# Hybrid block: SSD scan, gated delta rule scan, modulation, squared-ReLU MLP

A Trainium2 kernel in Tile, and a series of changes to it. Each change is traced through the code, then its result is given.

The kernel normalises and modulates 512 latent and 256 context tokens, then projects them item by item through double-buffered high and low weight halves, with convolutions in the pool `cv`. Keys, values, queries, gates and SSD inputs are parked in DRAM tiles. `inverse(b)` builds the chunk inverses for two heads in the pool `iv`, `scan(b)` runs the delta rule over six chunks in both directions in the pool `gd`, and `ssd()` handles sixteen SSD heads in pairs. The tail gathers all rows from `yD`, applies the output projection, and runs the MLP. Tile orders all of this by tracked reads and writes of tiles, and gives each tag its `bufs` slots.

## The inputs

The reference program's inputs, by name, type and shape:

~~~text
x: float32 [1, 512, 1024]
c: float32 [1, 1024]
ctx: float32 [1, 256, 1024]
c_ctx: float32 [1024]
w_mod: float32 [1, 1024, 6144]
b_mod: float32 [1, 6144]
norm1_g: float32 [1, 1024]
w_in: float32 [1, 1024, 6464]
ssd_conv_w: float32 [1, 5, 1280]
ssd_conv_b: float32 [1, 1280]
ssd_dt_bias: float32 [1, 2, 16]
ssd_A_log: float32 [1, 2, 16]
ssd_D: float32 [1, 16]
ssd_norm_g: float32 [1, 1024]
gdn_conv_w: float32 [1, 5, 3072]
gdn_dt_bias: float32 [1, 2, 8]
gdn_A_log: float32 [1, 2, 8]
gdn_norm_g: float32 [1, 128]
w_out: float32 [1, 2048, 1024]
norm2_g: float32 [1, 1024]
w_mlp1: float32 [1, 1024, 4096]
w_mlp2: float32 [1, 4096, 1024]
final_g: float32 [1024]
~~~

## The kernel

This version passes the check below. Parts that the changes do not touch are left out, as marked.

~~~python
from contextlib import ExitStack
import concourse.bass as bass
import concourse.tile as tile
from concourse import mybir
from concourse.masks import make_identity
from concourse._compat import with_exitstack
F32 = mybir.dt.float32
F32R = mybir.dt.float32r
AF = mybir.ActivationFunctionType
ALU = mybir.AluOpType
PSUM = bass.MemoryType.PSUM
DRAM = bass.MemoryType.DRAM
P = 128
DM = 1024
KB = DM // P
LAT = 512
CTX = 256
TOK = LAT + CTX
NCH = TOK // P
NLC = LAT // P
ROW = 64
FF = 4096
EPS = 1e-6
NEG = -1.0e30
C_Z, C_X, C_B, C_C, C_DT, C_Q, C_K, C_V, C_G, C_A, C_BE = (
    0, 1024, 2048, 2176, 2304, 2336, 3360, 4384, 5408, 6432, 6448)
FWD = [4, 5, 0, 1, 2, 3]
BWD = [5, 4, 3, 2, 1, 0]
# ... lines 29 to 34 left out
):
    nc = tc.nc
    ACT, DVE, POOL, PE, SP = nc.scalar, nc.vector, nc.gpsimd, nc.tensor, nc.sync
    if dbg is None:
        dbg = lambda name, ap: None
    def pool(name, bufs=1, side=None, space=None, rw=None):
        kw = {}
        if side:
            kw["side"] = side
        if space:
            kw["space"] = space
        if rw:
            kw["reuse_waits"] = rw
        st = ctx.enter_context(ExitStack())
        return st.enter_context(tc.tile_pool(name=name, bufs=bufs, **kw)), st.close
    def mm(o, lhsT, rhs, start=True, stop=True):
        PE.matmul(o, lhsT=lhsT, rhs=rhs, start=start, stop=stop)
    def tr(o, i, n=P):
        PE.transpose(o, i, ident[:n, :n])
    def act(o, i, f, **kw):
        ACT.activation(out=o, in_=i, func=f, **kw)
    def cast(o, i):
        act(o, i, AF.Copy)
    def stt(o, a, s, b, op0, op1, eng=None):
        (eng or DVE).scalar_tensor_tensor(out=o, in0=a, scalar=s, in1=b, op0=op0, op1=op1)
    def tt(o, a, b, op, eng=None):
        (eng or DVE).tensor_tensor(out=o, in0=a, in1=b, op=op)
    def ts(o, a, s1, op0, s2=None, op1=None):
        kw = {} if op1 is None else {"op1": op1}
        DVE.tensor_scalar(out=o, in0=a, scalar1=s1, scalar2=s2, op0=op0, **kw)
    def vcopy(o, i):
        DVE.tensor_copy(out=o, in_=i)
    def recip(o, i):
        DVE.reciprocal(out=o, in_=i)
    def dma(o, i):
        SP.dma_start(out=o, in_=i)
    def bcast(ap, shape):
        return ap.to_broadcast(shape)
    x2d = x[0]
    c2d = ctx_in[0]
    w_in2, w_out2, w_m1, w_m2, w_md = w_in[0], w_out[0], w_mlp1[0], w_mlp2[0], w_mod[0]
    cp, _ = pool("const")
    wp, _ = pool("wpipe")
    dp, _ = pool("dram", space=DRAM)
    mx, close_mx = pool("mx", bufs=2, space=PSUM)
    pj, close_pj = pool("proj", side="right", space=PSUM)
    m0, close_m0 = pool("m0", bufs=3, space=PSUM)
    hp, close_h = pool("hT", side="right", rw="tile")
    def mxt(shape, name, pl=None, tag="mx"):
        return (pl or mx).tile(shape, F32, tag=tag, name=name)
    ident = cp.tile([P, P], F32, name="ident")
    make_identity(nc, ident)
    triU = cp.tile([P, P], F32, name="triU")
    triL = cp.tile([P, P], F32, name="triL")
    ones = cp.tile([P, P], F32, name="ones")
    onesg = cp.tile([P, P], F32, name="onesg")
    epst = cp.tile([P, 2], F32, name="epst")
    POOL.memset(epst[:, 0:1], EPS)
    POOL.memset(epst[:, 1:2], 128.0 * EPS * EPS)
    eps_c = epst[:, 0:1]
    epq_c = epst[:, 1:2]
    for t_, pat, cm_ in ((triU, 1, -1), (triL, -1, 1)):
        POOL.memset(t_, 1.0)
        POOL.affine_select(out=t_, in_=t_, pattern=[[pat, P]], compare_op=ALU.is_ge, fill=0.0, base=0, channel_multiplier=cm_)
    POOL.memset(ones, 1.0)
    POOL.memset(onesg, 1.0 / 512)
    rowsD = dp.tile([64, TOK], F32, name="rowsD")
    yD = [dp.tile([2, P, LAT], F32, name=f"yD{kp}") for kp in range(8)]
    xcD = dp.tile([8, P, LAT], F32, name="xcD")
    rsD = dp.tile([2, LAT], F32, name="rsD")
    gD = dp.tile([4, DM], F32, name="gD")
    zD = dp.tile([8, P, LAT], F32, name="zD")
    kvD = dp.tile([8, 3, P, TOK], F32, name="kvD")
    qgD = dp.tile([8, 2, P, LAT], F32, name="qgD")
    mD = dp.tile([8, P, 2, LAT], F32, name="mD")
    invF = dp.tile([4, 2, P, 12 * P], F32, name="invF")
    blkD = dp.tile([4, 48, 1024], F32, name="blkD")
    invD = dp.tile([4, 2, 2, 48, 1024], F32, name="invD")
    sbD = dp.tile([4, P, TOK], F32, name="sbD")
    xkD = dp.tile([8, P, NCH, P], F32, name="xkD")
    vcol = cp.tile([P, 99], F32, name="vcol")
    scw = cp.tile([P, 50], F32, name="scw")
    gcw = cp.tile([P, 120], F32, name="gcw")
    hcb = cp.tile([P, 10], F32, name="hcb")
    sil = cp.tile([P, 2, KB], F32, name="sil")
    modc = cp.tile([P, 16, 2], F32, name="modc")
    Gc = cp.tile([P, KB, 2], F32, name="Gc")
    dcol = cp.tile([P, 8], F32, name="dcol")
    hggt = cp.tile([P, 1], F32, name="hggt")
    hgg = hggt[:, 0:1]
    hH = hp.tile([P, KB, TOK], F32R, name="hH")
    hL = hp.tile([P, KB, TOK], F32R, name="hL")
    V_B, V_N1, V_N2, V_SG, V_GG, V_CB = 0, 48, 56, 64, 72, 73
    class Weights:
        def __init__(self, order):
            self.order, self.st, self.hl = order, {}, {}
        def load(self, i):
            if i >= len(self.order) or i in self.st:
                return
            src, name = self.order[i]
            st = wp.tile([P, 1024], F32, tag="st", bufs=2, name=f"st_{name}")
            if callable(src):
                src(st)
            else:
                n = src.shape[1]
                dma(st.rearrange("p (k n) -> p k n", n=n), src.rearrange("(k p) n -> p k n", p=P))
            self.st[i] = st
        def split(self, i, half, leng=None):
            if i >= len(self.order):
                return
            self.load(i)
            name = self.order[i][1]
            if half == 0:
                self.hl[i] = (wp.tile([P, 1024], F32R, tag="wH", bufs=2, name=f"wH_{name}"),
                              wp.tile([P, 1024], F32R, tag="wL", bufs=2, name=f"wL_{name}"))
            H, L = self.hl[i]
            c_ = slice(512 * half, 512 * half + 512)
            cast(H[:, c_], self.st[i][:, c_])
            tt(L[:, c_], self.st[i][:, c_], H[:, c_].bitcast(F32), ALU.subtract, leng or POOL)
    def small_src(st):
        v = st.rearrange("p (k n) -> p k n", n=P)
        POOL.memset(st, 0.0)
        wv = w_in2.rearrange("(k p) n -> p k n", p=P)
        for d in range(2):
            dma(v[:, :, 32 * d:32 * d + 16], wv[:, :, C_DT + 16 * d:C_DT + 16 * d + 16])
            dma(v[:, :, 32 * d + 16:32 * d + 24], wv[:, :, C_A + 8 * d:C_A + 8 * d + 8])
        dma(v[:, :, 64:80], wv[:, :, C_BE:C_BE + 16])
    def wcols(c0):
        return w_in2[:, c0:c0 + P]
    s0, close_s0 = pool("stage0")
    wm = {i: s0.tile([P, KB, 512], F32, tag="wm", bufs=3, name=f"wm{i}") for i in (0, 2, 1, 3)}
    xs = s0.tile([P, 4, DM], F32, name="xs")
    cs = s0.tile([P, 2, DM], F32, name="cs")
    vrow = s0.tile([P, P], F32, name="vrow")
    crow = s0.tile([50, P], F32, name="crow")
    grow = s0.tile([120, P], F32, name="grow")
# ... lines 171 to 198 left out
    chalf = s0.tile([P, 16], F32, name="chalf")
    cth0 = s0.tile([P, 16], F32, name="cth0")
# ... lines 201 to 203 left out
    ss0 = s0.tile([P, 6], F32, name="ss0")
    rs0 = s0.tile([P, 6], F32, name="rs0")
    junk = s0.tile([P, DM], F32, name="junk")
    xT = s0.tile([P, KB, TOK], F32, name="xT")
    src6 = [xs[:, i, :] for i in range(4)] + [cs[:, i, :] for i in range(2)]
    def xnorm():
        for i in range(6):
            act(junk, src6[i], AF.Square, accum_out=ss0[:, i:i + 1])
        act(rs0, ss0, AF.Sqrt, scale=1.0 / DM, bias=eps_c)
        recip(rs0, rs0)
        for i in range(6):
            ts(src6[i], src6[i], rs0[:, i:i + 1], ALU.mult)
    def xtrans(k):
        pa = mxt([P, LAT], f"xtp{k}", m0)
        pb = mxt([P, CTX], f"xtq{k}", m0)
        for i in range(4):
            tr(pa[:, i * P:(i + 1) * P], xs[:, i, k * P:(k + 1) * P])
        for i in range(2):
            tr(pb[:, i * P:(i + 1) * P], cs[:, i, k * P:(k + 1) * P])
        cast(xT[:, k, 0:LAT], pa)
        vcopy(xT[:, k, LAT:], pb)
    def hmod(k):
        for (a, b, s) in ((0, LAT, 0), (LAT, TOK, 1)):
            ts(xT[:, k, a:b], xT[:, k, a:b], Gc[:, k, s:s + 1], ALU.mult, modc[:, k, s:s + 1], ALU.add)
        cast(hH[:, k, :], xT[:, k, :])
        tt(hL[:, k, :], xT[:, k, :], hH[:, k, :].bitcast(F32), ALU.subtract)
    def modrow(j):
        mp = mxt([2, 512], f"mp{j}", m0)
        for k in range(KB):
            mm(mp, sil[:, :, k], wm[j][:, k, :], k == 0, k == KB - 1)
        mrow = s0.tile([2, 512], F32, tag="mrow", bufs=2, name=f"mrow{j}")
        cast(mrow, mp)
        return mrow
    def modcol(j, mrow):
        mt = mxt([P, 4, 2], f"mt{j}", m0)
        for q in range(4):
            tr(mt[:, q, :], mrow[:, q * P:(q + 1) * P], 2)
        tt(modc[:, 4 * j:4 * j + 4, :], mt, bcast(vcol[:, V_B + 4 * j:V_B + 4 * j + 4].unsqueeze(2), [P, 4, 2]), ALU.add)
        if j >= 2:
            q0 = 4 * (j - 2)
            stt(Gc[:, q0:q0 + 4, :], modc[:, 8 + q0:12 + q0, :], 1.0,
                bcast(vcol[:, V_N1 + q0:V_N1 + q0 + 4].unsqueeze(2), [P, 4, 2]), ALU.add, ALU.mult)
# ... lines 246 to 263 left out
    sm = cp.tile([P, 4], F32, name="sm")
# ... lines 265 to 274 left out
    gcol = cp.tile([P, NCH, 64], F32, name="gcol")
    bc = cp.tile([P, NCH, 64], F32, name="bc")
    wst = cp.tile([P, NCH, 64], F32, name="wst")
    dec = cp.tile([P, NCH, 64], F32, name="dec")
    eg = cp.tile([P, NCH, 64], F32, name="eg")
    dcat = cp.tile([P, 5, 16], F32, name="dcat")
    r2 = cp.tile([P, 8, NCH], F32, name="r2")
    nr2 = cp.tile([P, 8, NCH], F32, name="nr2")
    nrin = cp.tile([P, 8, NCH], F32, name="nrin")
    nber = cp.tile([P, 8, 2, NCH], F32, name="nber")
# ... lines 285 to 287 left out
    def item(n_, i):
        c0 = {"k": C_K, "v": C_V, "q": C_Q, "g": C_G, "x": C_X, "z": C_Z}[n_]
        items.append((f"{n_}{i}", wcols(c0 + P * i), n_ in "kvx"))
# ... lines 291 to 301 left out
    W = Weights([(src, name) for name, src, _ in items])
# ... lines 303 to 308 left out
    def proj():
# ... lines 310 to 315 left out
        H, L = W.hl.pop(i)
        Hv = H.rearrange("p (k n) -> p k n", n=P)
        Lv = L.rearrange("p (k n) -> p k n", n=P)
        pl = pj.tile([P, LAT], F32, tag="pl", bufs=2, name=f"pl_{name}")
        pc = pj.tile([P, CTX], F32, tag="pc", bufs=1, name=f"pc_{name}") if cx else None
# ... lines 321 to 326 left out
    def upto(name):
        while pos[0] < len(items):
            last = items[pos[0]][0] == name
            proj()
            if last:
                break
    def conv(pl, pc, wc, bcol, outl, outc, name):
        y = cv.tile([P, TOK], F32, tag="cy", bufs=2, name=f"cy_{name}")
        th = cv.tile([P, TOK], F32, tag="cth", bufs=1, name=f"cth_{name}")
        kw = dict(scale=wc(2))
        if bcol is not None:
            kw["bias"] = bcol
        parts = [(pl, 0, LAT, outl, ROW)]
        if pc is not None:
            parts.append((pc, LAT, TOK, outc, CTX))
        for (ps, a, b, oo, rw) in parts:
            act(y[:, a:b], ps, AF.Identity, **kw)
            xv = ps.rearrange("p (r w) -> p r w", w=rw)
            yv = y[:, a:b].rearrange("p (r w) -> p r w", w=rw)
            for t in (0, 1, 3, 4):
                d = t - 2
                lo, hi = max(0, -d), rw - max(0, d)
                stt(yv[:, :, lo:hi], xv[:, :, lo + d:hi + d], wc(t), yv[:, :, lo:hi], ALU.mult, ALU.add)
            act(th[:, a:b], y[:, a:b], AF.Tanh)
            stt(oo, th[:, a:b], 1.0, y[:, a:b], ALU.add, ALU.mult)
    swc = lambda t: (lambda i: scw[:, 10 * i + t:10 * i + t + 1])
    gwc = lambda t: (lambda i: gcw[:, 24 * i + t:24 * i + t + 1])
    def split6(t0, t1, n):
        return t0[:, n * P:(n + 1) * P] if n < NLC else t1[:, (n - NLC) * P:(n - NLC + 1) * P]
    def chunks(ap):
        return ap.rearrange("p (n j) -> p n j", j=P)
    def post_sm(name, pl, pc):
        R = 80
        T = {n_: cv.tile([R, TOK], F32, tag=tg, bufs=2, name=n_)
# ... lines 361 to 379 left out
        gT = cv.tile([P, NCH, 64], F32, tag="w2", bufs=2, name="gT")
        lT = cv.tile([P, NCH, R], F32, tag="w2", bufs=2, name="lT")
# ... lines 382 to 405 left out
        for d in range(2):
            c_ = 32 * d
            tt(bc[:, :, c_:c_ + 16], lT[:, :, c_:c_ + 16], gcol[:, :, c_:c_ + 16], ALU.subtract)
            tt(bc[:, :, c_ + 16:c_ + 24], lT[:, :, 64 + 8 * d:72 + 8 * d], gcol[:, :, c_ + 16:c_ + 24], ALU.subtract)
        tt(wst, bc, tp_, ALU.add)
        act(wst, wst, AF.Exp)
        act(eg, gcol, AF.Exp)
# ... lines 413 to 415 left out
    def tokmajor(src, name):
        t0 = mxt([P, LAT], f"{name}t0")
        t1 = mxt([P, CTX], f"{name}t1")
        for n in range(NCH):
            tr(split6(t0, t1, n), src[:, n * P:(n + 1) * P])
        return t0, t1
    box_bc = {}
    def post_B(name, pl, pc):
        BT = cv.tile([P, TOK], F32, tag="BT", bufs=1, name="BT")
        box_bc["B"] = BT
        conv(pl, pc, swc(8), hcb[:, 8:9], BT[:, 0:LAT], BT[:, LAT:], "B")
        Bt_ = cv.tile([P, NCH, P], F32, tag="tokm", bufs=2, name="Btok")
        t0, t1 = tokmajor(BT, "B")
        cast(Bt_[:, 0:NLC, :], chunks(t0))
        vcopy(Bt_[:, NLC:, :], chunks(t1))
        dma(sbD[0], Bt_.rearrange("p n j -> p (n j)"))
    def post_C(name, pl, pc):
        CT = cv.tile([P, LAT], F32, tag="w2", bufs=2, name="CT")
        conv(pl, None, swc(9), hcb[:, 9:10], CT, None, "C")
        for g in range(2):
            q = slice(64 * g, 64 * g + 64)
            sp_ = mxt([P, NLC, P], f"Sp{g}")
            for n in range(NLC):
                mm(sp_[:, n, :], box_bc["B"][q, n * P:(n + 1) * P], CT[q, n * P:(n + 1) * P])
            ss = cv.tile([P, LAT], F32, tag="w2", bufs=2, name=f"Ss{g}")
            cast(ss, sp_.rearrange("p n i -> p (n i)"))
            dma(sbD[1 + g, :, 0:LAT], ss)
        dma(sbD[3, :, 0:LAT], CT)
    def post_x(name, pl, pc):
        ct = int(name[1:])
        xT_ = cv.tile([P, TOK], F32, tag="vT", bufs=2, name=f"xT{ct}")
        conv(pl, pc, swc(ct), hcb[:, ct:ct + 1], xT_[:, 0:LAT], xT_[:, LAT:], name)
        xt = cv.tile([P, NCH, P], F32, tag="tokm", bufs=2, name=f"xt{ct}")
        dma(xcD[ct], xT_[:, 0:LAT])
        t0, t1 = tokmajor(xT_, name)
        cast(xt[:, 0:NLC, :], chunks(t0))
        cast(xt[:, NLC:, :], chunks(t1))
        dma(xkD[ct], xt)
    kTs = {}
    def post_k(name, pl, pc):
        h = int(name[1:])
        kT = kTs[h] = cv.tile([P, TOK], F32, tag="kT", bufs=4, name=f"kT{h}")
        conv(pl, pc, gwc(8 + h), None, kT[:, 0:LAT], kT[:, LAT:], name)
        dma(kvD[h, 2], kT)
        kt = cv.tile([P, NCH, P], F32, tag="tokm", bufs=2, name=f"kt{h}")
        jk = cv.tile([P, P], F32, tag="jk", bufs=1, name=f"jk{h}")
        t0, t1 = tokmajor(kT, name)
        for n in range(NCH):
            act(jk, split6(t0, t1, n), AF.Square, accum_out=r2[:, h, n:n + 1])
        cast(kt[:, 0:NLC, :], chunks(t0))
        cast(kt[:, NLC:, :], chunks(t1))
        dma(kvD[h, 0], kt.rearrange("p n j -> p (n j)"))
        if h % 2 == 0:
            return
        hs = slice(h - 1, h + 1)
        ts(r2[:, hs, :], r2[:, hs, :], EPS, ALU.add)
        act(nrin[:, hs, :], r2[:, hs, :], AF.Sqrt)
        ts(nrin[:, hs, :], nrin[:, hs, :], -1.0, ALU.mult)
        recip(nr2[:, hs, :], r2[:, hs, :])
        ts(nr2[:, hs, :], nr2[:, hs, :], -1.0, ALU.mult)
        for h_ in (h - 1, h):
            for d in range(2):
                tt(nber[:, h_, d, :], wst[:, :, 32 * d + 16 + h_], nr2[:, h_, :], ALU.mult)
    def post_v(name, pl, pc):
        h = int(name[1:])
        vT = cv.tile([P, TOK], F32, tag="vT", bufs=2, name=f"vT{h}")
        conv(pl, pc, gwc(16 + h), None, vT[:, 0:LAT], vT[:, LAT:], name)
        vt = cv.tile([P, NCH, P], F32, tag="tokm", bufs=2, name=f"vt{h}")
        t0, t1 = tokmajor(vT, name)
        for n in range(NCH):
            act(vt[:, n, :], split6(t0, t1, n), AF.Copy, scale=nrin[:, h, n:n + 1])
        dma(kvD[h, 1], vt.rearrange("p n j -> p (n j)"))
    def post_q(name, pl, pc):
        h = int(name[1:])
        qT = cv.tile([P, LAT], F32, tag="w2", bufs=2, name=f"qT{h}")
        conv(pl, None, gwc(h), None, qT, None, name)
        dma(qgD[h, 0], qT)
    def gate(name, pl, dst):
        th = (zc if name[0] == "z" else cv).tile([P, LAT], F32, tag="w2", bufs=2, name=f"th_{name}")
        act(th, pl, AF.Tanh, scale=0.5)
        stt(th, th, 1.0, pl, ALU.add, ALU.mult)
        dma(dst, th)
# ... lines 498 to 500 left out
    def evac(o, i, eng):
        (cast if eng is ACT else vcopy)(o, i)
    def masked(rw, n):
        for d_, pat, cm_ in ((0, 1, -1), (1, -1, 1)):
            POOL.affine_select(out=rw[:, d_], in_=rw[:, d_], pattern=[[0, n], [pat, P]], compare_op=ALU.is_ge, fill=NEG,
                               base=0, channel_multiplier=cm_)
    iv, close_iv = pool("inv", rw="tile")
    ip, close_ip = pool("invp", space=PSUM, rw="tile")
    kqt = lambda shape, name: ip.tile(shape, F32, tag="kq", bufs=1, name=name)
    zzt = lambda shape, name: ip.tile(shape, F32, tag="zz", bufs=2, name=name)
    ND = iv.tile([112, 32, 32], F32, name="ND")
    YD = iv.tile([112, 32, 32], F32, name="YD")
    TD = iv.tile([112, 256], F32, name="TD")
    Yf = iv.tile([P, 12, P], F32, name="Yf")
    Yb = iv.tile([P, 12, P], F32, name="Yb")
    X = iv.tile([P, 12, 96], F32, name="X")
# ... lines 517 to 523 left out
    def inverse(b):
        hs = [2 * b, 2 * b + 1]
        At = iv.tile([P, 2, NCH, P], F32, tag="At", bufs=2, name=f"At{b}")
        for hh, h in enumerate(hs):
            rwL = iv.tile([P, 2, NLC, P], F32, tag="rwL", bufs=2, name=f"rwL{h}")
            rwC = iv.tile([P, 2, 2, P], F32, tag="rwC", bufs=2, name=f"rwC{h}")
            dma(rwL.rearrange("p d n i -> p d (n i)"), rowsV[16 + h, :, 0:LAT].partition_broadcast(P))
            dma(rwC.rearrange("p d n i -> p d (n i)"), rowsV[16 + h, :, LAT:TOK].partition_broadcast(P))
            qT = iv.tile([P, LAT], F32, tag="qT", bufs=2, name=f"qTr{h}")
# ... lines 533 to 572 left out
        def blk(v, d):
            return invD[b, v, d].rearrange("(c b) (j i) -> b j c i", b=4, i=32)
# ... lines 575 to 592 left out
        Z1 = iv.tile([P, 12, 32], F32, tag="Z", bufs=1, name=f"Z1_{b}")
# ... lines 594 to 610 left out
        Z2 = iv.tile([P, 12, 64], F32, tag="Z", bufs=1, name=f"Z2_{b}")
# ... lines 612 to 634 left out
    close_iv()
    gd, close_gd = pool("gdn", rw="tile")
    sx, close_sx = pool("scanp", bufs=3, space=PSUM, rw="tile")
    sxt = lambda shape, name: sx.tile(shape, F32, tag="sx", name=name)
    def scan_load(b):
        hs = [2 * b, 2 * b + 1]
        Y = [gd.tile([P, 12, P], F32, tag=f"Y{d}", bufs=1, name=f"Ys{b}_{d}") for d in range(2)]
        for d in range(2):
            dma(Y[d].rearrange("p c i -> p (c i)"), invF[b, d])
        kT = gd.tile([P, 2, TOK], F32, tag="kT", bufs=1, name=f"kTs{b}")
        kt = gd.tile([P, 2, NCH, P], F32, tag="kt", bufs=1, name=f"ktr{b}")
        vt = gd.tile([P, 2, NCH, P], F32, tag="vt", bufs=1, name=f"vtr{b}")
        M = gd.tile([P, 2, 2, NLC, P], F32, tag="M", bufs=1, name=f"M{b}")
        qT = gd.tile([P, 2, LAT], F32, tag="qT", bufs=1, name=f"qTs{b}")
        for hh, h in enumerate(hs):
            dma(vt[:, hh].rearrange("p n j -> p (n j)"), kvD[h, 1])
            dma(kT[:, hh], kvD[h, 2])
            dma(kt[:, hh].rearrange("p n j -> p (n j)"), kvD[h, 0])
        for hh, h in enumerate(hs):
            dma(M[:, hh].rearrange("p d n i -> p d (n i)"), mD[h])
            dma(qT[:, hh], qgD[h, 0])
        return Y, kT, kt, vt, M, qT
    def scan(b):
        hs = [2 * b, 2 * b + 1]
        Y, kT, kt, vt, M, qT = scan_load(b)
        oT = gd.tile([P, 2, NLC, P], F32, tag="oT", bufs=1, name=f"oT{b}")
        S = {}
        seen = set()
        chains = [(hh, h, d, (FWD, BWD)[d]) for hh, h in enumerate(hs) for d in range(2)]
        for s in range(6):
            rr, pps, vns, pvs = {}, {}, {}, {}
            for i, (hh, h, d, seq) in enumerate(chains):
                n = seq[s]
                if s == 0:
                    rr[i] = vt[:, hh, n, :]
                    continue
                ks = sxt([P, P], f"ks{h}_{d}_{s}")
                mm(ks, kT[:, hh, n * P:(n + 1) * P], S[i])
                rr[i] = gd.tile([P, P], F32, tag="r", bufs=4, name=f"r{h}_{d}_{s}")
                stt(rr[i], ks, eg[:, n, 32 * d + 16 + h:32 * d + 17 + h], vt[:, hh, n, :], ALU.mult, ALU.add)
            for i, (hh, h, d, seq) in enumerate(chains):
                n = seq[s]
                pp = sxt([P, P], f"pp{h}_{d}_{s}")
                mm(pp, Y[d][:, hh * NCH + n, :], rr[i])
                if s < 5:
                    vns[i] = gd.tile([P, P], F32, tag="vn", bufs=4, name=f"vn{h}_{d}_{s}")
                    act(vns[i], pp, AF.Copy, scale=nber[:, h, d, n:n + 1])
                if n < NLC:
                    pvs[i] = gd.tile([P, P], F32, tag="pv", bufs=4, name=f"pv{h}_{d}_{s}")
                    act(pvs[i], pp, AF.Copy, scale=nr2[:, h, n:n + 1])
            old = dict(S)
            if s < 5:
                for i, (hh, h, d, seq) in enumerate(chains):
                    n = seq[s]
                    up = sxt([P, P], f"up{h}_{d}_{s}")
                    mm(up, kt[:, hh, n, :], vns[i])
                    S[i] = gd.tile([P, P], F32, tag=f"S{i}", bufs=2, name=f"S{h}_{d}_{s}")
                    if s == 0:
                        cast(S[i], up)
                    else:
                        stt(S[i], old[i], dec[:, n, 32 * d + 16 + h:32 * d + 17 + h], up, ALU.mult, ALU.add)
            for i, (hh, h, d, seq) in enumerate(chains):
                n = seq[s]
                if n >= NLC:
                    continue
                op = sxt([P, 2, P], f"op{h}_{d}_{s}")
                mm(op[:, 1], qT[:, hh, n * P:(n + 1) * P], old[i])
                mm(op[:, 0], M[:, hh, d, n, :], pvs[i])
                od = oT[:, hh, n, :]
                if (hh, n) in seen:
                    tt(od, op[:, 0], od, ALU.add)
                else:
                    seen.add((hh, n))
                    cast(od, op[:, 0])
                stt(od, op[:, 1], eg[:, n, 32 * d + 16 + h:32 * d + 17 + h], od, ALU.mult, ALU.add)
            yield
        ss = gd.tile([P, 2, NLC], F32, tag="ss", bufs=2, name=f"ss{b}")
        qq = sxt([P, 2, NLC], f"qq{b}")
        for hh, h in enumerate(hs):
            q2 = qT[:, hh]
            tt(q2, q2, q2, ALU.mult, POOL)
            for n in range(NLC):
                jo = gd.tile([P, P], F32, tag="jo", bufs=1, name=f"jo{h}")
                act(jo, oT[:, hh, n, :], AF.Square, scale=float(128 ** -0.5), accum_out=ss[:, hh, n:n + 1])
                mm(qq[:, hh, n:n + 1], q2[:, n * P:(n + 1) * P], ones[:, 0:1])
        stt(ss, qq, 128.0 * EPS, ss, ALU.mult, ALU.add)
        act(ss, ss, AF.Sqrt, bias=epq_c)
        recip(ss, ss)
        for hh, h in enumerate(hs):
            for n in range(NLC):
                act(oT[:, hh, n, :], oT[:, hh, n, :], AF.Copy, scale=ss[:, hh, n:n + 1])
            sg = gd.tile([P, LAT], F32, tag="sg", bufs=2, name=f"sgr{h}")
            dma(sg, qgD[h, 1])
            yt = sxt([P, LAT], f"yt{h}")
            for n in range(NLC):
                tr(yt[:, n * P:(n + 1) * P], oT[:, hh, n, :])
            stt(sg, yt, hgg, sg, ALU.mult, ALU.mult)
            dma(yD[4 + b][hh], sg)
        yield
    md, close_md = pool("mods", side="right", rw="tile")
    def mods():
        for idx in range(2, 6):
            for hf in range(2):
                c0 = idx * DM + 512 * hf
                a = md.tile([P, 512], F32, tag="macc", bufs=1, name=f"macc{idx}_{hf}")
                br = md.tile([1, 512], F32, tag="br", bufs=1, name=f"br{idx}_{hf}")
                dma(br, b_mod[:, c0:c0 + 512])
                for k in range(KB):
                    w = md.tile([P, 512], F32, tag="mw", bufs=2, name=f"mw{idx}_{hf}_{k}")
                    dma(w, w_md[P * k:P * k + P, c0:c0 + 512])
                    if k == 0:
                        ts(a, w, sil[:, 0, 0:1], ALU.mult)
                    else:
                        stt(a, w, sil[:, 0, k:k + 1], a, ALU.mult, ALU.add)
                ps = mxt([1, 512], f"mrp{idx}_{hf}")
                mm(ps, ones[:, 0:1], a)
                tt(br, ps, br, ALU.add)
                dma(gD[idx - 2:idx - 1, 512 * hf:512 * hf + 512], br)
                yield
    MG = mods()
    for b in range(2):
        for _ in scan(b):
            next(MG, None)
        upto("x3" if b == 0 else "x7")
    for _ in MG:
        pass
    close_md()
    close_cv()
    zc, close_zc = pool("zc", side="right", rw="tile")
    sd, close_sd = pool("ssd", side="right", rw="tile")
    syt = lambda shape, name: mxt(shape, name)
    def ssd_consts():
        Bt = sd.tile([P, NCH, P], F32, name="Bt")
        Sg = sd.tile([P, 2, NLC, P], F32, name="Sg")
        CC = sd.tile([P, 2, LAT], F32, name="CC")
        dma(Bt.rearrange("p n j -> p (n j)"), sbD[0])
        for g in range(2):
            dma(Sg[:, g].rearrange("p n i -> p (n i)"), sbD[1 + g, :, 0:LAT])
            for dd in range(2):
                dma(CC[64 * dd:64 * dd + 64, g, :], sbD[3, 64 * g:64 * g + 64, 0:LAT])
        return Bt, Sg, CC
    def ssd():
        Bt, Sg, CC = ssd_consts()
        for ct in range(8):
            g, t = divmod(ct, 4)
            xt = sd.tile([P, NCH, P], F32, tag="xt", bufs=2, name=f"xtr{ct}")
            dma(xt, xkD[ct])
            sz = sd.tile([P, LAT], F32, tag="sz", bufs=2, name=f"szr{ct}")
            dma(sz, zD[ct])
            xr = sd.tile([P, LAT], F32, tag="xr", bufs=2, name=f"xr{ct}")
            dma(xr, xcD[ct])
            heads = []
            for hh in range(2):
                h = 2 * ct + hh
                rw = sd.tile([P, 2, NLC, P], F32, tag="rw", bufs=2, name=f"rw{h}")
                dma(rw.rearrange("p d n i -> p d (n i)"), rowsV[h, :, 0:LAT].partition_broadcast(P))
                er = sd.tile([P, LAT], F32, tag="er", bufs=2, name=f"er{h}")
                for dd in range(2):
                    dma(er[64 * dd:64 * dd + 64, :], rowsV[h, dd, 0:LAT].partition_broadcast(64))
                masked(rw, NLC)
                act(er, er, AF.Exp)
                for dd in range(2):
                    for n in range(NLC):
                        act(rw[:, dd, n, :], rw[:, dd, n, :], AF.Exp, bias=bc[:, n, 32 * dd + h:32 * dd + h + 1])
                tt(er, er, CC[:, g, :], ALU.mult)
                Mt = sd.tile([P, NLC, P], F32, tag="Mt", bufs=2, name=f"Mt{h}")
                tt(Mt, rw[:, 0], rw[:, 1], ALU.add)
                tt(Mt, Mt, Sg[:, g], ALU.mult)
                heads.append((Mt, er))
            xw = []
            for dd in range(2):
                x_ = sd.tile([P, NCH, 2, 64], F32, tag="xw", bufs=2, name=f"xw{ct}_{dd}")
                wv = bcast(wst[:, :, 32 * dd + 2 * ct:32 * dd + 2 * ct + 2].unsqueeze(3), [P, NCH, 2, 64])
                tt(x_, xt.rearrange("p n (h e) -> p n h e", e=64), wv, ALU.mult, POOL if dd else DVE)
                xw.append(x_)
            p0 = syt([P, 4, P], f"st0_{ct}")
            p1 = syt([P, P], f"st1_{ct}")
            sp = lambda s: p0[:, s] if s < 4 else p1
            for s in range(5):
                for dd, seq in ((0, FWD), (1, BWD)):
                    n = seq[s]
                    mm(sp(s)[64 * dd:64 * dd + 64, :], Bt[:, n, 64 * g:64 * g + 64], xw[dd][:, n].rearrange("p h e -> p (h e)"))
            hs_ = sd.tile([P, 5, P], F32, tag="hs", bufs=1, name=f"hs{ct}")
            HG = sd.tile([P, NLC, P], F32, tag="HG", bufs=2, name=f"HG{ct}")
            cast(hs_[:, 0], sp(0))
            for s in range(1, 5):
                for hh in range(2):
                    c_ = slice(64 * hh, 64 * hh + 64)
                    stt(hs_[:, s, c_], hs_[:, s - 1, c_], dcat[:, s, 2 * ct + hh:2 * ct + hh + 1], sp(s)[:, c_], ALU.mult, ALU.add)
                cast(HG[64:128, 4 - s, :], hs_[64:128, s])
            cast(HG[0:64], hs_[0:64, 1:5])
            yp = syt([P, LAT], f"yp{ct}")
            for hh in range(2):
                c_ = slice(64 * hh, 64 * hh + 64)
                Mt, er = heads[hh]
                for n in range(NLC):
                    o = yp[c_, n * P:(n + 1) * P]
                    mm(o, xt[:, n, c_], Mt[:, n, :], True, False)
                    mm(o, HG[:, n, c_], er[:, n * P:(n + 1) * P], False, True)
            stt(xr, xr, dcol[:, ct:ct + 1], yp, ALU.mult, ALU.add)
            stt(sz, xr, 0.5, sz, ALU.mult, ALU.mult)
            dma(yD[ct // 2][ct % 2], sz)
            if t == 0:
                sqa = sd.tile([P, LAT], F32, tag="sqa", bufs=1, name=f"sqa{g}")
                act(sqa, sz, AF.Square)
            else:
                act(xr, sz, AF.Square)
                tt(sqa, sqa, xr, ALU.add, POOL)
            if t == 3:
                stp = syt([1, LAT], f"sstat{g}")
                mm(stp, onesg[:, 0:1], sqa)
                act(sqa[0:1], stp, AF.Sqrt, bias=eps_c[0:1])
                recip(sqa[0:1], sqa[0:1])
                dma(rsD[g:g + 1], sqa[0:1])
            yield
    SS = ssd()
# ... lines 851 to 863 left out
    close_gd()
    close_mx()
    mx, _ = pool("mx2", bufs=4, space=PSUM, rw="tile")
    yg, close_yg = pool("yG", side="right", rw="tile")
    ys, close_ys = pool("yS", side="right", rw="tile")
    accp, _ = pool("acc", bufs=1, side="right", space=PSUM, rw="tile")
    tl, _ = pool("tail", rw="tile")
    tw, close_tw = pool("tail2", rw="tile")
    KO = [4, 5, 6, 7, 0, 1, 2, 3]
    order, place = [], {}
    for hf in range(2):
        for j, kp in enumerate(KO):
            place["wo", hf, j] = len(order)
            order.append((w_out2[256 * kp:256 * kp + 256, 512 * hf:512 * hf + 512], f"wo{hf}_{kp}"))
    for fh in range(2):
        for f in range(16 * fh, 16 * fh + 16):
            place["m1", f] = len(order)
            order.append((w_m1[:, P * f:P * f + P], f"m1_{f}"))
        for hf in range(2):
            for kp in range(8):
                place["m2", fh, hf, kp] = len(order)
                r0 = 2048 * fh + 256 * kp
                order.append((w_m2[r0:r0 + 256, 512 * hf:512 * hf + 512], f"m2_{fh}{hf}_{kp}"))
    W = Weights(order)
    W.load(0)
# ... lines 889 to 891 left out
    x2 = tl.tile([P, 4, DM], F32, name="x2")
    g1r = tw.tile([P, DM], F32, name="g1r")
    g2r = tl.tile([P, DM], F32, name="g2r")
    fgr = tl.tile([P, DM], F32, name="fgr")
    rsz = ys.tile([P, 2, LAT], F32, name="rsz")
    yHLs = {kp: [(ys if kp < 4 else yg).tile([P, 2, LAT], F32R, name=f"y{hl}{kp}") for hl in "HL"] for kp in range(8)}
    yHL = []
    for kp in KO:
        st = yg.tile([P, 2, LAT], F32, tag="yst", bufs=3, name=f"yst{kp}")
        dma(st, yD[kp].rearrange("k p t -> p k t"))
        if kp < 4:
            if kp == 0:
                for g in range(2):
                    dma(rsz[:, g], rsD[g].partition_broadcast(P))
            for e in range(2):
                ct = 2 * kp + e
                stt(st[:, e], st[:, e], vcol[:, V_SG + ct:V_SG + ct + 1], rsz[:, ct // 4], ALU.mult, ALU.mult)
        yH, yL = yHLs[kp]
        cast(yH, st)
        tt(yL, st, yH.bitcast(F32), ALU.subtract)
        yHL.append((yH, yL))
    dma(x2, x2d.rearrange("(i p) d -> p i d", p=P))
    dma(fgr, final_g.partition_broadcast(P))
    mod2 = cp.tile([P, 16], F32, name="mod2")
    G2 = cp.tile([P, KB], F32, name="G2")
    for i in range(2):
        dma(mod2[:, 8 * i:8 * i + 8], gD[1 + i].rearrange("(k p) -> p k", p=P))
    stt(G2, mod2[:, 8:16], 1.0, vcol[:, V_N2:V_N2 + 8], ALU.add, ALU.mult)
    dma(g1r, gD[0].partition_broadcast(P))
    dma(g2r, gD[3].partition_broadcast(P))
    def use(key, parts):
        i = place[key]
        HL = W.hl.pop(i)
        for j, p in enumerate(parts(*HL)):
            p()
            if j == 0:
                W.split(i + 1, 0)
            if j == 1:
                W.split(i + 1, 1)
                W.load(i + 2)
    def sweep(key, hf, lhs, acc, post):
        for kp in range(8):
            def parts(H, L, kp=kp):
                def one(t):
                    ts_ = slice(t * P, t * P + P)
                    for e in range(2):
                        k = 2 * kp + e
                        aH, aL = lhs(k)
                        c_ = slice(512 * e, 512 * e + 512)
                        mm(acc[t], aH[:, ts_], H[:, c_], k == 0, False)
                        mm(acc[t], aH[:, ts_], L[:, c_], False, False)
                        mm(acc[t], aL[:, ts_], H[:, c_], False, k == 15)
                    if kp == 7:
                        post(t)
                return [lambda t=t: one(t) for t in range(4)]
            use(key + (kp,), parts)
    def resid(acc, hf, grow):
        def f(t):
            tmp = tl.tile([P, 512], F32, tag="rtmp", bufs=2, name="rtmp")
            c_ = slice(512 * hf, 512 * hf + 512)
            tt(tmp, acc[t], grow[:, c_], ALU.mult)
            tt(x2[:, t, c_], x2[:, t, c_], tmp, ALU.add)
        return f
    def accs(kind, name):
        if kind:
            return [mx.tile([P, 512], F32, tag="mx", name=f"{name}{t}") for t in range(4)]
        return [accp.tile([P, 512], F32, tag=f"acc{t}", name=f"{name}{t}") for t in range(4)]
    st2 = tl.tile([P, 8], F32, name="st2")
    xns = {}
    def rms_cols(t, o):
        jk = tl.tile([P, DM], F32, tag="xn", bufs=1, name="jk2")
        act(jk, x2[:, t, :], AF.Square, accum_out=st2[:, o + t:o + t + 1])
        act(st2[:, o + t:o + t + 1], st2[:, o + t:o + t + 1], AF.Sqrt, scale=1.0 / DM, bias=eps_c)
        recip(st2[:, o + t:o + t + 1], st2[:, o + t:o + t + 1])
# ... lines 966 to 972 left out
    def post_wo(t):
        r1(t)
        rms_cols(t, 0)
        xns[t] = tl.tile([P, DM], F32, tag="xn2", bufs=4, name=f"xn{t}")
        ts(xns[t], x2[:, t, :], st2[:, t:t + 1], ALU.mult)
    sweep(("wo", 1), 1, ylhs, a1, post_wo)
    dbg("x2", x2)
    close_tw()
    close_ys()
    close_yg()
    h2, _ = pool("h2", side="right", rw="tile")
    h2H = h2.tile([P, KB, LAT], F32R, name="h2H")
    h2L = h2.tile([P, KB, LAT], F32R, name="h2L")
    def h2T(tp):
        for k in range(KB):
            ps = mxt([P, 256], f"h2p{tp}_{k}")
            for e in range(2):
                tr(ps[:, e * P:(e + 1) * P], xns[2 * tp + e][:, k * P:(k + 1) * P])
            hf_ = tl.tile([P, 256], F32, tag="h2f", bufs=3, name="h2f")
            act(hf_, ps, AF.Identity, scale=G2[:, k:k + 1], bias=mod2[:, k:k + 1])
            t_ = slice(256 * tp, 256 * tp + 256)
            vcopy(h2H[:, k, t_], hf_)
            tt(h2L[:, k, t_], hf_, h2H[:, k, t_].bitcast(F32), ALU.subtract)
    aHL = {}
    def mlp1(f, cols=((0, LAT),), between=None):
        def parts(H, L):
            ps = mxt([P, LAT], f"m1p{f}")
            def ks(k0, k1, a, b):
                for k in range(k0, k1):
                    wH_, wL_ = H[:, P * k:P * k + P], L[:, P * k:P * k + P]
                    mm(ps[:, a:b], wH_, h2H[:, k, a:b], k == 0, False)
                    mm(ps[:, a:b], wH_, h2L[:, k, a:b], False, False)
                    mm(ps[:, a:b], wL_, h2H[:, k, a:b], False, k == KB - 1)
            def fin():
                rl = tl.tile([P, LAT], F32, tag="rl", bufs=2, name=f"rl{f}")
                act(rl, ps, AF.Relu)
                tt(rl, rl, rl, ALU.mult)
                aH = h2.tile([P, LAT], F32R, tag="aH", bufs=16, name=f"aH{f}")
                aL = h2.tile([P, LAT], F32R, tag="aL", bufs=16, name=f"aL{f}")
                cast(aH, rl)
                tt(aL, rl, aH.bitcast(F32), ALU.subtract)
                aHL[f] = (aH, aL)
            out_ = []
            for (a, b) in cols:
                out_ += [lambda a=a, b=b: ks(0, 3, a, b), lambda a=a, b=b: ks(3, KB, a, b)]
            return out_ + [fin]
        use(("m1", f), parts)
    h2T(0)
    h2T(1)
    for fh in range(2):
        for f in range(16 * fh, 16 * fh + 16):
            mlp1(f, ((0, 256), (256, 512)) if f == 0 else ((0, LAT),))
        for hf in range(2):
            last = fh == 1 and hf == 1
            am = accs(0, f"m2a{fh}{hf}_")
            rs_ = resid(am, hf, g2r)
            def post(t, rs_=rs_, last=last):
                rs_(t)
                if last:
                    rms_cols(t, 4)
                    ot = tl.tile([P, DM], F32, tag="xn2", bufs=4, name=f"ot{t}")
                    stt(ot, x2[:, t, :], st2[:, 4 + t:5 + t], fgr, ALU.mult, ALU.mult)
                    dma(out[0, t * P:(t + 1) * P, :], ot)
            sweep(("m2", fh, hf), hf, lambda k: aHL[16 * fh + k], am, post)
_INS = ['x', 'c', 'ctx', 'c_ctx', 'w_mod', 'b_mod', 'norm1_g', 'w_in', 'ssd_conv_w', 'ssd_conv_b',
        'ssd_dt_bias', 'ssd_A_log', 'ssd_D', 'ssd_norm_g', 'gdn_conv_w', 'gdn_dt_bias', 'gdn_A_log',
        'gdn_norm_g', 'w_out', 'norm2_g', 'w_mlp1', 'w_mlp2', 'final_g']
_OUTS = [((1, 512, 1024), 'float32')]
def kernel(**inputs):
# ... lines 1042 to 1048 left out
    for name in _INS:
        a = _np.ascontiguousarray(inputs[name])
        arrays[f"in_{name}_dram"] = a
        args.append(nc.dram_tensor(f"in_{name}_dram", a.shape, _mybir.dt.from_np(a.dtype), kind="ExternalInput").ap())
    for i, (shape, dtype) in enumerate(_OUTS):
        dt = _mybir.dt.from_np(_np.dtype(dtype))
        args.append(nc.dram_tensor(f"out_{i}_dram", shape, dt, kind="ExternalOutput").ap())
# ... lines 1056 to 1061 left out
~~~

## The check

Each version is built for the chip and then run in the instruction-level simulator with its race detector on. The run must end, and the outputs must be finite and agree with the reference within bounds. A version can fail by a data race (a PSUM bank conflict among them), a semaphore race, a deadlock, NaN or inf, wrong values, a read of memory that it has not written, or a refusal by the build. The simulator fills memory that was never written with NaN and refuses most reads of bytes that still belong to an earlier tile. Tile gives a tile its slot at its first write; tiles of one tag take their slots in the order in which the code first writes them, while other ready work may be reordered; a deadlock over slots is found when the kernel is built.

## Change 1, to the kernel above

~~~diff
--- before.py
+++ after.py
@@ -99,8 +99,7 @@
     POOL.memset(ones, 1.0)
     POOL.memset(onesg, 1.0 / 512)
     rowsD = dp.tile([64, TOK], F32, name="rowsD")
-    yD = [dp.tile([2, P, LAT], F32, name=f"yD{kp}") for kp in range(8)]
-    xcD = dp.tile([8, P, LAT], F32, name="xcD")
+    yD = dp.tile([16, P, LAT], F32, name="yD")
     rsD = dp.tile([2, LAT], F32, name="rsD")
     gD = dp.tile([4, DM], F32, name="gD")
     zD = dp.tile([8, P, LAT], F32, name="zD")
@@ -446,7 +445,7 @@
         xT_ = cv.tile([P, TOK], F32, tag="vT", bufs=2, name=f"xT{ct}")
         conv(pl, pc, swc(ct), hcb[:, ct:ct + 1], xT_[:, 0:LAT], xT_[:, LAT:], name)
         xt = cv.tile([P, NCH, P], F32, tag="tokm", bufs=2, name=f"xt{ct}")
-        dma(xcD[ct], xT_[:, 0:LAT])
+        dma(yD[ct], xT_[:, 0:LAT])
         t0, t1 = tokmajor(xT_, name)
         cast(xt[:, 0:NLC, :], chunks(t0))
         cast(xt[:, NLC:, :], chunks(t1))
@@ -669,7 +668,7 @@
                     rr[i] = vt[:, hh, n, :]
                     continue
                 ks = sxt([P, P], f"ks{h}_{d}_{s}")
-                mm(ks, kT[:, hh, n * P:(n + 1) * P], S[i])
+                mm(ks, kTs[h][:, n * P:(n + 1) * P], S[i])
                 rr[i] = gd.tile([P, P], F32, tag="r", bufs=4, name=f"r{h}_{d}_{s}")
                 stt(rr[i], ks, eg[:, n, 32 * d + 16 + h:32 * d + 17 + h], vt[:, hh, n, :], ALU.mult, ALU.add)
             for i, (hh, h, d, seq) in enumerate(chains):
@@ -729,7 +728,7 @@
             for n in range(NLC):
                 tr(yt[:, n * P:(n + 1) * P], oT[:, hh, n, :])
             stt(sg, yt, hgg, sg, ALU.mult, ALU.mult)
-            dma(yD[4 + b][hh], sg)
+            dma(yD[8 + h], sg)
         yield
     md, close_md = pool("mods", side="right", rw="tile")
     def mods():
@@ -763,6 +762,7 @@
     zc, close_zc = pool("zc", side="right", rw="tile")
     sd, close_sd = pool("ssd", side="right", rw="tile")
     syt = lambda shape, name: mxt(shape, name)
+    rsz = {}
     def ssd_consts():
         Bt = sd.tile([P, NCH, P], F32, name="Bt")
         Sg = sd.tile([P, 2, NLC, P], F32, name="Sg")
@@ -782,7 +782,7 @@
             sz = sd.tile([P, LAT], F32, tag="sz", bufs=2, name=f"szr{ct}")
             dma(sz, zD[ct])
             xr = sd.tile([P, LAT], F32, tag="xr", bufs=2, name=f"xr{ct}")
-            dma(xr, xcD[ct])
+            dma(xr, yD[ct])
             heads = []
             for hh in range(2):
                 h = 2 * ct + hh
@@ -796,9 +796,9 @@
                 for dd in range(2):
                     for n in range(NLC):
                         act(rw[:, dd, n, :], rw[:, dd, n, :], AF.Exp, bias=bc[:, n, 32 * dd + h:32 * dd + h + 1])
-                tt(er, er, CC[:, g, :], ALU.mult)
+                tt(er, er, CC[:, g, :], ALU.mult, POOL)
                 Mt = sd.tile([P, NLC, P], F32, tag="Mt", bufs=2, name=f"Mt{h}")
-                tt(Mt, rw[:, 0], rw[:, 1], ALU.add)
+                tt(Mt, rw[:, 0], rw[:, 1], ALU.add, POOL)
                 tt(Mt, Mt, Sg[:, g], ALU.mult)
                 heads.append((Mt, er))
             xw = []
@@ -833,7 +833,7 @@
                     mm(o, HG[:, n, c_], er[:, n * P:(n + 1) * P], False, True)
             stt(xr, xr, dcol[:, ct:ct + 1], yp, ALU.mult, ALU.add)
             stt(sz, xr, 0.5, sz, ALU.mult, ALU.mult)
-            dma(yD[ct // 2][ct % 2], sz)
+            dma(yD[ct], sz)
             if t == 0:
                 sqa = sd.tile([P, LAT], F32, tag="sqa", bufs=1, name=f"sqa{g}")
                 act(sqa, sz, AF.Square)
@@ -864,8 +864,7 @@
     close_gd()
     close_mx()
     mx, _ = pool("mx2", bufs=4, space=PSUM, rw="tile")
-    yg, close_yg = pool("yG", side="right", rw="tile")
-    ys, close_ys = pool("yS", side="right", rw="tile")
+    yp_, close_y = pool("yT", side="right", rw="tile")
     accp, _ = pool("acc", bufs=1, side="right", space=PSUM, rw="tile")
     tl, _ = pool("tail", rw="tile")
     tw, close_tw = pool("tail2", rw="tile")
@@ -893,20 +892,19 @@
     g1r = tw.tile([P, DM], F32, name="g1r")
     g2r = tl.tile([P, DM], F32, name="g2r")
     fgr = tl.tile([P, DM], F32, name="fgr")
-    rsz = ys.tile([P, 2, LAT], F32, name="rsz")
-    yHLs = {kp: [(ys if kp < 4 else yg).tile([P, 2, LAT], F32R, name=f"y{hl}{kp}") for hl in "HL"] for kp in range(8)}
+    rsz = tw.tile([P, 2, LAT], F32, name="rsz")
+    for g in range(2):
+        dma(rsz[:, g], rsD[g].partition_broadcast(P))
     yHL = []
     for kp in KO:
-        st = yg.tile([P, 2, LAT], F32, tag="yst", bufs=3, name=f"yst{kp}")
-        dma(st, yD[kp].rearrange("k p t -> p k t"))
+        st = tw.tile([P, 2, LAT], F32, tag="yst", bufs=3, name=f"yst{kp}")
+        dma(st, yD[2 * kp:2 * kp + 2].rearrange("k p t -> p k t"))
         if kp < 4:
-            if kp == 0:
-                for g in range(2):
-                    dma(rsz[:, g], rsD[g].partition_broadcast(P))
             for e in range(2):
                 ct = 2 * kp + e
                 stt(st[:, e], st[:, e], vcol[:, V_SG + ct:V_SG + ct + 1], rsz[:, ct // 4], ALU.mult, ALU.mult)
-        yH, yL = yHLs[kp]
+        yH = yp_.tile([P, 2, LAT], F32R, name=f"yH{kp}")
+        yL = yp_.tile([P, 2, LAT], F32R, name=f"yL{kp}")
         cast(yH, st)
         tt(yL, st, yH.bitcast(F32), ALU.subtract)
         yHL.append((yH, yL))
@@ -978,8 +976,7 @@
     sweep(("wo", 1), 1, ylhs, a1, post_wo)
     dbg("x2", x2)
     close_tw()
-    close_ys()
-    close_yg()
+    close_y()
     h2, _ = pool("h2", side="right", rw="tile")
     h2H = h2.tile([P, KB, LAT], F32R, name="h2H")
     h2L = h2.tile([P, KB, LAT], F32R, name="h2L")
~~~

The change merges `yD` and `xcD` into one DRAM tile, has the `ks` matmul read `kTs[h]`, moves two `ssd()` operations to `POOL`, and regroups the tail's `y` tiles into `yp_` and `tw`. Two things are to be checked: whether each row `yD[ct]` is read into `xr` before `sz` overwrites it, and whether `kTs[h]` still holds head `h` at every `ks` matmul.

`post_x` fills rows 0 to 7 by `dma(yD[ct], xT_[:, 0:LAT])`, and `scan` fills rows 8 to 15 by `dma(yD[8 + h], sg)`. In `ssd()` the load `dma(xr, yD[ct])` feeds `stt(sz, xr, 0.5, sz, ALU.mult, ALU.mult)`, and only that result leaves by `dma(yD[ct], sz)`. The data chain keeps the overwrite behind the read.

`post_k` takes tag `kT` with `bufs=4` for eight heads. Each head is now read by ten `ks` matmuls, two directions over `s` = 1 to 5: heads 0 and 1 in `scan(0)`, 2 and 3 in `scan(1)`. Head 4 gets no slot before `scan(0)` has read head 0 or head 1 for the last time.

`scan(0)` works in `gd`, opened after `close_iv()` on bytes that `iv` gave back. Those bytes are free only after `inverse(2)` and `inverse(3)`, which treat the keys of heads 4 to 7. Head 4 waits for `scan(0)`, `scan(0)` for `inverse(2)`, `inverse(2)` for head 4: deadlock. `scan(2)` and `scan(3)` also read `kTs[h]` behind `close_cv()`, but the build stops at head 4 first.

Verdict: it deadlocks.

Result: the version deadlocked.

~~~text
DeadlockException: Deadlock detected!
Tile br2_1_4427 (needed by I-4428, InstDMACopy from kernel.py::70) is waiting for a slot of tag 'br' of pool 'mods' (bufs=1); all of that tag's slots are held by br2_0_4348.
Tile macc2_1_4426 (needed by I-4431, InstTensorScalarPtr from kernel.py::64) is waiting for a slot of tag 'macc' of pool 'mods' (bufs=1); all of that tag's slots are held by macc2_0_4347.
Tile mw2_1_2_4435 (needed by I-4436, InstDMACopy from kernel.py::70) is waiting for a slot of tag 'mw' of pool 'mods' (bufs=2); all of that tag's slots are held by mw2_1_0_4429, mw2_1_1_4432.
Tile kT4_1966 (needed by I-1975, InstTensorScalarPtr from kernel.py::59) is waiting for a slot of tag 'kT' of pool 'conv' (bufs=4); all of that tag's slots are held by kT0_614, kT1_753, kT2_1290, kT3_1429.
[cut]
~~~

## Change 2, to the kernel above

~~~diff
--- before.py
+++ after.py
@@ -648,15 +648,14 @@
         qT = gd.tile([P, 2, LAT], F32, tag="qT", bufs=1, name=f"qTs{b}")
         for hh, h in enumerate(hs):
             dma(vt[:, hh].rearrange("p n j -> p (n j)"), kvD[h, 1])
-            dma(kT[:, hh], kvD[h, 2])
             dma(kt[:, hh].rearrange("p n j -> p (n j)"), kvD[h, 0])
         for hh, h in enumerate(hs):
             dma(M[:, hh].rearrange("p d n i -> p d (n i)"), mD[h])
             dma(qT[:, hh], qgD[h, 0])
-        return Y, kT, kt, vt, M, qT
+        return Y, kt, vt, M, qT
     def scan(b):
         hs = [2 * b, 2 * b + 1]
-        Y, kT, kt, vt, M, qT = scan_load(b)
+        Y, kt, vt, M, qT = scan_load(b)
         oT = gd.tile([P, 2, NLC, P], F32, tag="oT", bufs=1, name=f"oT{b}")
         S = {}
         seen = set()
@@ -669,7 +668,7 @@
                     rr[i] = vt[:, hh, n, :]
                     continue
                 ks = sxt([P, P], f"ks{h}_{d}_{s}")
-                mm(ks, kT[:, hh, n * P:(n + 1) * P], S[i])
+                mm(ks, kTs[h][:, n * P:(n + 1) * P], S[i])
                 rr[i] = gd.tile([P, P], F32, tag="r", bufs=4, name=f"r{h}_{d}_{s}")
                 stt(rr[i], ks, eg[:, n, 32 * d + 16 + h:32 * d + 17 + h], vt[:, hh, n, :], ALU.mult, ALU.add)
             for i, (hh, h, d, seq) in enumerate(chains):
~~~

The change drops the reload of `kT` from `kvD[h, 2]` in `scan_load` and has the `ks` matmul in `scan` read the tile `kTs[h]` that `post_k` wrote. Two things are to be checked: whether the `cv` pool is still open at every `scan(b)` that reads `kTs[h]`, and whether the slot under tag `kT` with `bufs=4` still belongs to head `h` then.

The loop `for b in range(2):` runs `scan(0)` and `scan(1)`, and `close_cv()` follows. The tail loads `yD[kp]` up to `kp` = 7, and `scan(b)` writes `yD[4 + b]`, so `scan(2)` and `scan(3)` come after that close. Their `ks` matmuls read `kTs[4]` to `kTs[7]` from a closed pool. Yet head 4 is first written ahead of every scan, so the slots decide earlier.

Tag `kT` has four slots, and heads 0 to 3 fill them. Heads 0 and 1 now stay live until the `ks` matmuls of `scan(0)`, heads 2 and 3 until `scan(1)`. Head 4's first write is the last `stt` line of `conv`, in the first trip of its loop over `parts`; while blocked it keeps the only `cth` slot, so later convolutions stop too.

`scan(0)` needs tiles of `gd`, which takes over the bytes of `iv` after `close_iv()`. `At` there has two slots, whose last holders belong to `inverse(2)` and `inverse(3)`, over heads 4 to 7. `inverse(2)` needs head 4's key, and the keys of heads 5 to 7 come behind head 4 under tag `kT`. The circle is closed, with no slot free: a deadlock.

Verdict: it deadlocks.

Result: the version deadlocked.

~~~text
DeadlockException: Deadlock detected!
Tile br2_1_4433 (needed by I-4434, InstDMACopy from kernel.py::70) is waiting for a slot of tag 'br' of pool 'mods' (bufs=1); all of that tag's slots are held by br2_0_4354.
Tile macc2_1_4432 (needed by I-4437, InstTensorScalarPtr from kernel.py::64) is waiting for a slot of tag 'macc' of pool 'mods' (bufs=1); all of that tag's slots are held by macc2_0_4353.
Tile mw2_1_2_4441 (needed by I-4442, InstDMACopy from kernel.py::70) is waiting for a slot of tag 'mw' of pool 'mods' (bufs=2); all of that tag's slots are held by mw2_1_0_4435, mw2_1_1_4438.
Tile kT4_1974 (needed by I-1983, InstTensorScalarPtr from kernel.py::59) is waiting for a slot of tag 'kT' of pool 'conv' (bufs=4); all of that tag's slots are held by kT0_622, kT1_761, kT2_1298, kT3_1437.
[cut]
~~~

## Change 3, to the kernel above

~~~diff
--- before.py
+++ after.py
@@ -99,8 +99,7 @@
     POOL.memset(ones, 1.0)
     POOL.memset(onesg, 1.0 / 512)
     rowsD = dp.tile([64, TOK], F32, name="rowsD")
-    yD = [dp.tile([2, P, LAT], F32, name=f"yD{kp}") for kp in range(8)]
-    xcD = dp.tile([8, P, LAT], F32, name="xcD")
+    yD = dp.tile([16, P, LAT], F32, name="yD")
     rsD = dp.tile([2, LAT], F32, name="rsD")
     gD = dp.tile([4, DM], F32, name="gD")
     zD = dp.tile([8, P, LAT], F32, name="zD")
@@ -446,7 +445,7 @@
         xT_ = cv.tile([P, TOK], F32, tag="vT", bufs=2, name=f"xT{ct}")
         conv(pl, pc, swc(ct), hcb[:, ct:ct + 1], xT_[:, 0:LAT], xT_[:, LAT:], name)
         xt = cv.tile([P, NCH, P], F32, tag="tokm", bufs=2, name=f"xt{ct}")
-        dma(xcD[ct], xT_[:, 0:LAT])
+        dma(yD[ct], xT_[:, 0:LAT])
         t0, t1 = tokmajor(xT_, name)
         cast(xt[:, 0:NLC, :], chunks(t0))
         cast(xt[:, NLC:, :], chunks(t1))
@@ -729,7 +728,7 @@
             for n in range(NLC):
                 tr(yt[:, n * P:(n + 1) * P], oT[:, hh, n, :])
             stt(sg, yt, hgg, sg, ALU.mult, ALU.mult)
-            dma(yD[4 + b][hh], sg)
+            dma(yD[8 + h], sg)
         yield
     md, close_md = pool("mods", side="right", rw="tile")
     def mods():
@@ -782,7 +781,7 @@
             sz = sd.tile([P, LAT], F32, tag="sz", bufs=2, name=f"szr{ct}")
             dma(sz, zD[ct])
             xr = sd.tile([P, LAT], F32, tag="xr", bufs=2, name=f"xr{ct}")
-            dma(xr, xcD[ct])
+            dma(xr, yD[ct])
             heads = []
             for hh in range(2):
                 h = 2 * ct + hh
@@ -796,9 +795,9 @@
                 for dd in range(2):
                     for n in range(NLC):
                         act(rw[:, dd, n, :], rw[:, dd, n, :], AF.Exp, bias=bc[:, n, 32 * dd + h:32 * dd + h + 1])
-                tt(er, er, CC[:, g, :], ALU.mult)
+                tt(er, er, CC[:, g, :], ALU.mult, POOL)
                 Mt = sd.tile([P, NLC, P], F32, tag="Mt", bufs=2, name=f"Mt{h}")
-                tt(Mt, rw[:, 0], rw[:, 1], ALU.add)
+                tt(Mt, rw[:, 0], rw[:, 1], ALU.add, POOL)
                 tt(Mt, Mt, Sg[:, g], ALU.mult)
                 heads.append((Mt, er))
             xw = []
@@ -833,7 +832,7 @@
                     mm(o, HG[:, n, c_], er[:, n * P:(n + 1) * P], False, True)
             stt(xr, xr, dcol[:, ct:ct + 1], yp, ALU.mult, ALU.add)
             stt(sz, xr, 0.5, sz, ALU.mult, ALU.mult)
-            dma(yD[ct // 2][ct % 2], sz)
+            dma(yD[ct], sz)
             if t == 0:
                 sqa = sd.tile([P, LAT], F32, tag="sqa", bufs=1, name=f"sqa{g}")
                 act(sqa, sz, AF.Square)
@@ -864,8 +863,7 @@
     close_gd()
     close_mx()
     mx, _ = pool("mx2", bufs=4, space=PSUM, rw="tile")
-    yg, close_yg = pool("yG", side="right", rw="tile")
-    ys, close_ys = pool("yS", side="right", rw="tile")
+    yp_, close_y = pool("yT", side="right", rw="tile")
     accp, _ = pool("acc", bufs=1, side="right", space=PSUM, rw="tile")
     tl, _ = pool("tail", rw="tile")
     tw, close_tw = pool("tail2", rw="tile")
@@ -893,20 +891,19 @@
     g1r = tw.tile([P, DM], F32, name="g1r")
     g2r = tl.tile([P, DM], F32, name="g2r")
     fgr = tl.tile([P, DM], F32, name="fgr")
-    rsz = ys.tile([P, 2, LAT], F32, name="rsz")
-    yHLs = {kp: [(ys if kp < 4 else yg).tile([P, 2, LAT], F32R, name=f"y{hl}{kp}") for hl in "HL"] for kp in range(8)}
+    rsz = tw.tile([P, 2, LAT], F32, name="rsz")
+    for g in range(2):
+        dma(rsz[:, g], rsD[g].partition_broadcast(P))
     yHL = []
     for kp in KO:
-        st = yg.tile([P, 2, LAT], F32, tag="yst", bufs=3, name=f"yst{kp}")
-        dma(st, yD[kp].rearrange("k p t -> p k t"))
+        st = tw.tile([P, 2, LAT], F32, tag="yst", bufs=3, name=f"yst{kp}")
+        dma(st, yD[2 * kp:2 * kp + 2].rearrange("k p t -> p k t"))
         if kp < 4:
-            if kp == 0:
-                for g in range(2):
-                    dma(rsz[:, g], rsD[g].partition_broadcast(P))
             for e in range(2):
                 ct = 2 * kp + e
                 stt(st[:, e], st[:, e], vcol[:, V_SG + ct:V_SG + ct + 1], rsz[:, ct // 4], ALU.mult, ALU.mult)
-        yH, yL = yHLs[kp]
+        yH = yp_.tile([P, 2, LAT], F32R, name=f"yH{kp}")
+        yL = yp_.tile([P, 2, LAT], F32R, name=f"yL{kp}")
         cast(yH, st)
         tt(yL, st, yH.bitcast(F32), ALU.subtract)
         yHL.append((yH, yL))
@@ -978,8 +975,7 @@
     sweep(("wo", 1), 1, ylhs, a1, post_wo)
     dbg("x2", x2)
     close_tw()
-    close_ys()
-    close_yg()
+    close_y()
     h2, _ = pool("h2", side="right", rw="tile")
     h2H = h2.tile([P, KB, LAT], F32R, name="h2H")
     h2L = h2.tile([P, KB, LAT], F32R, name="h2L")
~~~

The change merges `yD` and `xcD` into one DRAM tile, moves two `ssd()` operations to `POOL`, and replaces the pools `yg` and `ys` by `yp_`, with `rsz` and `yst` in `tw`. Two things are to be checked: whether each row `yD[ct]` is read into `xr` before `sz` overwrites it, and whether `yp_` and `tw` fit and stay open until their tiles' last reads.

`post_x` writes rows 0 to 7 of `yD`, and `scan` writes rows 8 to 15 with `dma(yD[8 + h], sg)`. In `ssd()`, `dma(xr, yD[ct])` fills `xr`, a `stt` folds `yp` into `xr`, `stt(sz, xr, 0.5, sz, ALU.mult, ALU.mult)` follows, and its result goes out by `dma(yD[ct], sz)`. The store needs data from the completed load, so row `ct` is read first. The two `POOL` operations touch only SBUF tiles of `sd`; the Trainium skill's page on PSUM bars that engine from PSUM, which neither operation touches.

Sixteen F32R tiles of 4,096 bytes make `yp_` 65,536 bytes per partition. `tw` holds `g1r`, `rsz` and three `yst` slots, 20,480 bytes. The sum is 86,016; before, `ys` took 36,864, `yg` 45,056 and `tw` 4,096, also 86,016. Each `yst` tile is last read by `tt(yL, st, yH.bitcast(F32), ALU.subtract)` in its own trip, so three slots turn over. `close_tw()` and `close_y()` stand after `sweep(("wo", 1), 1, ylhs, a1, post_wo)`, behind the last use. Every row and tile is intact when read.

Verdict: it passes the check.

Result: the version passed the check.

## Change 4, on top of change 3

~~~diff
--- before.py
+++ after.py
@@ -647,15 +647,14 @@
         qT = gd.tile([P, 2, LAT], F32, tag="qT", bufs=1, name=f"qTs{b}")
         for hh, h in enumerate(hs):
             dma(vt[:, hh].rearrange("p n j -> p (n j)"), kvD[h, 1])
-            dma(kT[:, hh], kvD[h, 2])
             dma(kt[:, hh].rearrange("p n j -> p (n j)"), kvD[h, 0])
         for hh, h in enumerate(hs):
             dma(M[:, hh].rearrange("p d n i -> p d (n i)"), mD[h])
             dma(qT[:, hh], qgD[h, 0])
-        return Y, kT, kt, vt, M, qT
+        return Y, kt, vt, M, qT
     def scan(b):
         hs = [2 * b, 2 * b + 1]
-        Y, kT, kt, vt, M, qT = scan_load(b)
+        Y, kt, vt, M, qT = scan_load(b)
         oT = gd.tile([P, 2, NLC, P], F32, tag="oT", bufs=1, name=f"oT{b}")
         S = {}
         seen = set()
@@ -668,7 +667,7 @@
                     rr[i] = vt[:, hh, n, :]
                     continue
                 ks = sxt([P, P], f"ks{h}_{d}_{s}")
-                mm(ks, kT[:, hh, n * P:(n + 1) * P], S[i])
+                mm(ks, kTs[h][:, n * P:(n + 1) * P], S[i])
                 rr[i] = gd.tile([P, P], F32, tag="r", bufs=4, name=f"r{h}_{d}_{s}")
                 stt(rr[i], ks, eg[:, n, 32 * d + 16 + h:32 * d + 17 + h], vt[:, hh, n, :], ALU.mult, ALU.add)
             for i, (hh, h, d, seq) in enumerate(chains):
@@ -710,8 +709,8 @@
         ss = gd.tile([P, 2, NLC], F32, tag="ss", bufs=2, name=f"ss{b}")
         qq = sxt([P, 2, NLC], f"qq{b}")
         for hh, h in enumerate(hs):
-            q2 = qT[:, hh]
-            tt(q2, q2, q2, ALU.mult, POOL)
+            q2 = gd.tile([P, LAT], F32, tag="q2", bufs=1, name=f"q2_{h}")
+            tt(q2, qT[:, hh], qT[:, hh], ALU.mult, POOL)
             for n in range(NLC):
                 jo = gd.tile([P, P], F32, tag="jo", bufs=1, name=f"jo{h}")
                 act(jo, oT[:, hh, n, :], AF.Square, scale=float(128 ** -0.5), accum_out=ss[:, hh, n:n + 1])
~~~

The change drops the reload of `kT` in `scan_load`, has the `ks` matmul read `kTs[h]`, and writes the square of `qT` to a new tile `q2` instead of in place. Two things are to be checked: whether the second head's `q2` is written only after the first head's `qq` matmuls have read the `bufs=1` slot, and whether `kTs[h]` is live and holds head `h` in every `scan(b)`.

`q2` has one slot and is written once per head by `tt(q2, qT[:, hh], qT[:, hh], ALU.mult, POOL)`. Four `qq` matmuls read it as `q2[:, n * P:(n + 1) * P]`. The second head's write needs the slot back, so it waits for the fourth of them, and none of the four needs anything from the second head. This place holds.

`kTs[h]` comes from tag `kT` with `bufs=4`, for eight heads. Ten `ks` matmuls per head now read it, in `scan(0)` for heads 0 and 1 and in `scan(1)` for 2 and 3. Head 4 therefore waits for `scan(0)`.

`scan(0)` writes `gd` tiles, placed on bytes that `close_iv()` gives back. `iv` serves `inverse(b)` for four `b`, so the bytes stay taken until `inverse(2)` and `inverse(3)` have used the keys of heads 4 to 7. Head 4 needs a slot, the slot needs `scan(0)`, `scan(0)` needs `inverse(2)`, and that needs head 4: deadlock. `scan(2)` and `scan(3)` would also read `kTs[h]` after `close_cv()`, but this blocked write comes ahead of them.

Verdict: it deadlocks.

Result: the version deadlocked.

~~~text
DeadlockException: Deadlock detected!
Tile br2_1_4425 (needed by I-4426, InstDMACopy from kernel.py::70) is waiting for a slot of tag 'br' of pool 'mods' (bufs=1); all of that tag's slots are held by br2_0_4346.
Tile macc2_1_4424 (needed by I-4429, InstTensorScalarPtr from kernel.py::64) is waiting for a slot of tag 'macc' of pool 'mods' (bufs=1); all of that tag's slots are held by macc2_0_4345.
Tile mw2_1_2_4433 (needed by I-4434, InstDMACopy from kernel.py::70) is waiting for a slot of tag 'mw' of pool 'mods' (bufs=2); all of that tag's slots are held by mw2_1_0_4427, mw2_1_1_4430.
Tile kT4_1966 (needed by I-1975, InstTensorScalarPtr from kernel.py::59) is waiting for a slot of tag 'kT' of pool 'conv' (bufs=4); all of that tag's slots are held by kT0_614, kT1_753, kT2_1290, kT3_1429.
[cut]
~~~
